# A change to a kernel

A Trainium2 kernel in Tile. Each change is traced through the code before it is run; then its result is given, and at the end why.

## The inputs

From the reference program:

~~~python
D_MODEL = 1024
BATCH = 1
SEQ = 4096
DEPTH = 2
DEC_BATCH = 8
DEC_SEQ = 16
PAST_LEN = 2048
CHUNK = 64
N_A_LAYERS = DEPTH // 2
N_B_LAYERS = DEPTH - N_A_LAYERS
D_RNN = D_MODEL
N_RG_BLOCKS = 4
RG_BLOCK = D_RNN // N_RG_BLOCKS
CONV_WIDTH = 4
RG_C = 8.0
N_HEADS = 16
HEAD_DIM = 64
N_KV_HEADS = 2
GROUP = N_HEADS // N_KV_HEADS
WINDOW = 128
WIN_CHUNKS = WINDOW // CHUNK
EPS = 1e-6
kernel_name = "yoco_rglru_swa_sink_stream_step"
_drawn_inputs = setup_inputs
def setup_inputs(seed: int = 0) -> dict:
    key = jax.random.key(seed)
    ks = iter(jax.random.split(key, 32))
    nrm = lambda shape, scale: jax.random.normal(next(ks), shape, jnp.float32) * scale
    f32 = jnp.float32
    kv_len = min(WINDOW, PAST_LEN)
    u = jax.random.uniform(next(ks), (N_A_LAYERS, D_RNN), f32, 0.9, 0.999)
    a_base = u ** (1.0 / RG_C)
    a_lambda = jnp.log(a_base) - jnp.log1p(-a_base)
    return {
        "x_prompt": nrm((BATCH, SEQ, D_MODEL), 1.0),
        "x_sample": nrm((DEC_BATCH, DEC_SEQ, D_MODEL), 1.0),
        "cache_k": nrm((DEC_BATCH, kv_len, N_KV_HEADS, HEAD_DIM), 1.0),
        "cache_v": nrm((DEC_BATCH, kv_len, N_KV_HEADS, HEAD_DIM), 1.0),
        "state_conv": nrm((N_A_LAYERS, DEC_BATCH, CONV_WIDTH - 1, D_RNN), 1.0),
        "state_rglru": nrm((N_A_LAYERS, DEC_BATCH, D_RNN), 0.5),
        "a_norm": 1.0 + nrm((N_A_LAYERS, D_MODEL), 0.02),
        "a_w_in": nrm((N_A_LAYERS, D_MODEL, 2 * D_RNN), D_MODEL ** -0.5),
        "a_conv_w": nrm((N_A_LAYERS, CONV_WIDTH, D_RNN), CONV_WIDTH ** -0.5),
        "a_conv_b": nrm((N_A_LAYERS, D_RNN), 0.02),
        "a_gate_a_w": nrm((N_A_LAYERS, N_RG_BLOCKS, RG_BLOCK, RG_BLOCK), RG_BLOCK ** -0.5),
        "a_gate_a_b": nrm((N_A_LAYERS, D_RNN), 0.02),
        "a_gate_x_w": nrm((N_A_LAYERS, N_RG_BLOCKS, RG_BLOCK, RG_BLOCK), RG_BLOCK ** -0.5),
        "a_gate_x_b": nrm((N_A_LAYERS, D_RNN), 0.02),
        "a_lambda": a_lambda,
        "a_w_out": nrm((N_A_LAYERS, D_RNN, D_MODEL), D_RNN ** -0.5),
        "kv_norm": 1.0 + nrm((D_MODEL,), 0.02),
        "w_kv": nrm((D_MODEL, 2 * N_KV_HEADS * HEAD_DIM), D_MODEL ** -0.5),
        "k_norm": 1.0 + nrm((HEAD_DIM,), 0.02),
        "b_norm": 1.0 + nrm((N_B_LAYERS, D_MODEL), 0.02),
        "b_w_in": nrm((N_B_LAYERS, D_MODEL, 2 * N_HEADS * HEAD_DIM), D_MODEL ** -0.5),
        "q_norm": 1.0 + nrm((N_B_LAYERS, HEAD_DIM), 0.02),
        "sinks": nrm((N_B_LAYERS, N_HEADS), 0.5),
        "b_w_out": nrm((N_B_LAYERS, N_HEADS * HEAD_DIM, D_MODEL), (N_HEADS * HEAD_DIM) ** -0.5),
    }
def setup_inputs(seed=0):
    import zlib
    import numpy as np
    out = dict(_drawn_inputs(seed))
    spreads = {}
    factors = {'a_norm': 2.806,
     'a_gate_a_b': 8.0,
     'a_gate_x_b': 7.769,
     'kv_norm': 2.813,
     'k_norm': 2.894,
     'b_norm': 8.0,
     'q_norm': 8.0,
     'sinks': 34.256}
    for name, (base, spread) in spreads.items():
        noise = np.random.default_rng([zlib.crc32(name.encode()), seed]).standard_normal(out[name].shape)
        drawn = base * np.exp(spread * noise) if base else spread * noise
        out[name] = __import__('jax').numpy.asarray(drawn.astype(out[name].dtype))
    for name, factor in factors.items():
        out[name] = (out[name] * factor).astype(out[name].dtype)
    return out
~~~

## The kernel

This version passes the check below. Parts that the changes do not touch are left out, as marked.

~~~python
# ... lines 1 to 4 stand in the diff
from concourse.masks import make_identity
from concourse._compat import with_exitstack
F16 = mybir.dt.float16
BF16 = mybir.dt.bfloat16
F32 = mybir.dt.float32
U32 = mybir.dt.uint32
I32 = mybir.dt.int32
AF = mybir.ActivationFunctionType
OP = mybir.AluOpType
AX = mybir.AxisListType.X
PSUM = bass.MemoryType.PSUM
DRAM = bass.MemoryType.DRAM
P = 128
KT = 8
NB = 256
NS = 128
EPS = 1e-6
XS = 64.0
V_AN, V_CW, V_CB, V_BA, V_BX, V_LAM, V_KN, V_BN, V_QN = 0, 1, 5, 6, 7, 8, 9, 10, 11
OGS = 2.0 ** -39 * (1 - 2.0 ** -9)
PASSES = ((0, 0), (0, 1), (1, 0))
class Env:
    def col(self):
        self.ncol = getattr(self, "ncol", 0) + 1
        return self.cols[:, self.ncol - 1:self.ncol]
def after(e, i):
    return e.tc.issue_after(getattr(i, "ins", i))
def bc(ap, n):
    return ap.unsqueeze(2).to_broadcast([ap.shape[0], ap.shape[1], n])
def pow2_floor(e, m, div, lo, tag):
    nc = e.nc
    p = e.sm.tile(list(m.shape), F32, name="p2" + tag)
    nc.vector.tensor_scalar(p, m, 1.0 / div, lo, op0=OP.mult, op1=OP.max)
    nc.vector.tensor_scalar(p.bitcast(U32), p.bitcast(U32), 0x7F800000, None, op0=OP.bitwise_and)
    return p
def rsqrt(e, v, scale, eps, tag):
    nc = e.nc
    w = list(v.shape)
    x = e.sm.tile(w, F32, name="rx" + tag)
    y = e.sm.tile(w, F32, name="ry" + tag)
    t = e.sm.tile(w, F32, name="rt" + tag)
    if isinstance(eps, float):
        nc.vector.tensor_scalar(x, v, scale, eps, op0=OP.mult, op1=OP.add)
    else:
        nc.vector.scalar_tensor_tensor(x, v, scale, eps, op0=OP.mult, op1=OP.add)
    nc.vector.tensor_scalar(t.bitcast(U32), x.bitcast(U32), 1, None, op0=OP.logical_shift_right)
    nc.vector.tensor_scalar(y.bitcast(I32), t.bitcast(I32), -1.0, float(0x5F3759DF), op0=OP.mult, op1=OP.add)
    nc.vector.tensor_scalar(x, x, -0.5, None, op0=OP.mult)
    for _ in range(3):
# ... lines 54 to 57 left out
def absmax_rows(e, mx, fac, tag):
    m1 = e.sm.tile([P, 1], F32, name="m1" + tag)
    e.nc.vector.tensor_tensor_reduce(mx, mx, fac, scale=1.0, scalar=2.0 ** -100, op0=OP.mult, op1=OP.max, accum_out=m1)
# ... lines 61 to 63 left out
    ps = e.ps_s.tile([P, 512], F32, name=e.t_pss)[:, :P]
    nc.tensor.matmul(ps, m1.to_broadcast([P, P]), e.ident, start=True, stop=True)
    m2 = e.sm.tile([P, 1], F32, name="m2" + tag)
    nc.vector.tensor_reduce(m2, ps, axis=AX, op=OP.max)
# ... lines 68 to 75 left out
class Prep:
# ... lines 77 to 91 left out
    def largest(self, pieces):
        e = self.e
        for i, (k, c0, c1) in enumerate(self.ranges):
# ... lines 95 to 100 left out
    def rest(self, ends):
        if isinstance(ends, list):
            for k, t in enumerate(ends):
# ... lines 104 to 115 left out
    def finish(self):
# ... lines 117 to 125 left out
        for i, (k, c0, c1) in enumerate(self.ranges[self.pool:], self.pool):
            r = self.raw[k][:, c0:c1]
            nc.gpsimd.tensor_tensor(r, r, gs[:, i:i + 1].to_broadcast([P, c1 - c0]), op=OP.mult)
        for i, (k, c0, c1) in enumerate(self.ranges):
            f, r = w[:, k].bitcast(F16), self.raw[k][:, c0:c1]
            hi, lo = f[:, c0:c1], f[:, wid + c0:wid + c1]
            if i < self.pool:
                nc.scalar.activation(hi, r, AF.Copy, scale=gs[:, i:i + 1])
                self.ready = nc.vector.scalar_tensor_tensor(lo, r, gs[:, i:i + 1], hi, op0=OP.mult, op1=OP.subtract)
            else:
                nc.scalar.activation(hi, r, AF.Copy)
                nc.gpsimd.tensor_tensor(lo, r, hi, op=OP.subtract)
        return s_, si
def part(w, k, a, c0, c1):
    n = w.shape[-1]
    return w[:, k].bitcast(F16)[:, a * n + c0:a * n + c1]
def prep_slot(e, slot, src, fac, facabs, ends, wid=512, pool=6, act=()):
    w = e.wp.tile([P, KT, wid], F32, name=f"w{slot}")
    p = Prep(e, w, src, [(k, 0, wid) for k in range(KT)], ends, pool, act)
    return p.factors(fac, facabs) if ends is not None else p
def rstd_of(e, a, b, out):
    nc = e.nc
    w = list(out.shape)
    x, y, t = (e.sm.tile(w, F32, name=f"r{c}n{w[1]}", bufs=2 if w[1] < 4 else 1) for c in "xyt")
    if b is None:
        nc.vector.tensor_scalar(x, a, 1024 * EPS, None, op0=OP.add)
    else:
        nc.vector.scalar_tensor_tensor(x, a, 1024 * EPS, b, op0=OP.add, op1=OP.add)
    nc.vector.tensor_scalar(t.bitcast(U32), x.bitcast(U32), 1, None, op0=OP.logical_shift_right)
    nc.vector.tensor_scalar(y.bitcast(I32), t.bitcast(I32), -1.0, float(0x5F3759DF + (11 << 23)), op0=OP.mult, op1=OP.add)
    nc.vector.tensor_scalar(x, x, -0.5 * 2.0 ** -22, None, op0=OP.mult)
    for i in range(3):
        nc.vector.tensor_tensor(t, y, y, op=OP.mult)
        nc.vector.tensor_tensor(t, t, x, op=OP.mult)
        last = nc.vector.scalar_tensor_tensor(out if i == 2 else y, t, 1.5, y, op0=OP.add, op1=OP.mult)
    return last
def pair_rows(e, x, r, hi, lo):
    e.nc.scalar.activation(hi, x, AF.Copy, scale=r)
    e.nc.vector.scalar_tensor_tensor(lo, x, r, hi, op0=OP.mult, op1=OP.subtract)
def squares(e, x, out):
    junk = e.tmp.tile([P, 512], BF16, name="junk", bufs=1)
    e.nc.scalar.activation(junk, x, AF.Square, accum_out=out)
def mm3(e, ps, w, x, ks, every=None):
    nc = e.nc
    for i, k in enumerate(ks):
        for j, (a, b) in enumerate(PASSES):
            nc.tensor.matmul(ps, w(k, a), x(k, b), start=(i == 0 and j == 0), stop=(i == len(ks) - 1 and j == 2))
        if (i + 1) % (every or (2 if ps.shape[-1] > NB else 4)) == 0:
            yield
def run(gen):
    for _ in gen:
        pass
def weave(gens, sides):
    i = 0
    for f in sides.get(0, ()):
        f()
    for g in gens:
        for _ in g:
            i += 1
            for f in sides.get(i, ()):
                f()
    return i
def dyn_scale(e, mx, tag):
    nc = e.nc
    with e.tc.high_priority():
        s, p = inv_scale(e, absmax_rows(e, mx, e.one8[:, 0:mx.shape[1]], tag), 13, tag)
    si = e.sm.tile([P, 1], F32, name="di" + tag)
    nc.vector.tensor_scalar(si, p, 2.0 ** -13 / XS, None, op0=OP.mult)
    return s, si
def a_weights_head(e):
    nc = e.nc
    v = e.vec
    work = e.tmp.tile([P, 2, NB], F32, name="tr", bufs=1).rearrange("p a b -> p (a b)")
    t, z, z2, acc = (work[:, KT * i:KT * i + KT] for i in range(4))
    lam = v[:, V_LAM]
    nc.scalar.activation(t, lam, AF.Abs)
    nc.scalar.activation(t, t, AF.Exp, scale=-1.0)
    nc.vector.tensor_scalar(z, t, 2.0, None, op0=OP.add)
    nc.vector.reciprocal(z, z)
    nc.vector.tensor_tensor(z, z, t, op=OP.mult)
    nc.vector.tensor_tensor(z2, z, z, op=OP.mult)
    nc.vector.tensor_scalar(acc, z2, 1.0 / 21, 1.0 / 19, op0=OP.mult, op1=OP.add)
    for d in (17, 15, 13, 11, 9, 7, 5, 3, 1):
        nc.vector.tensor_tensor(acc, acc, z2, op=OP.mult)
        nc.vector.tensor_scalar(acc, acc, 1.0 / d, None, op0=OP.add)
    nc.vector.tensor_tensor(acc, acc, z, op=OP.mult)
    nc.vector.tensor_scalar(t, lam, 0.0, None, op0=OP.min)
    nc.vector.scalar_tensor_tensor(t, acc, -2.0, t, op0=OP.mult, op1=OP.add)
    e.clh = e.keep.tile([P, KT], F32, name="clh")
    e.nclh = e.keep.tile([P, KT], F32, name="nclh")
    nc.vector.tensor_scalar(e.clh, t, 4.0, None, op0=OP.mult)
    nc.vector.tensor_scalar(e.nclh, t, -4.0, None, op0=OP.mult)
    e.hb = e.keep.tile([P, 2, KT], F32, name="hb")
    nc.vector.tensor_scalar(e.hb, v[:, V_BA:V_BX + 1], 0.5, None, op0=OP.mult)
    e.acw = e.keep.tile([P, KT], F32, name="acw")
    nc.vector.tensor_tensor(e.acw, e.vabs[:, V_CW], e.vabs[:, V_CW + 1], op=OP.add)
    for k in (2, 3):
        nc.vector.tensor_tensor(e.acw, e.acw, e.vabs[:, V_CW + k], op=OP.add)
    e.sstate = e.keep.tile([P, NB], F32, name="sstate")
    sc = e.sstate[:, 0:192].rearrange("p (j b t) -> p j b t", j=KT, b=8)
    nc.sync.dma_start(sc, e.ins["state_conv"])
    e.sconv = sc
# ... lines 228 to 287 left out
def a_pair_gates(e, p):
    nc = e.nc
    _, gi = e.prep[p][1].finish()
# ... lines 291 to 299 left out
class BlockA:
# ... lines 301 to 307 left out
    def load(self):
        e = self.e
        self.x = [e.tmp.tile([P, 1024], F32, name="xt", bufs=2) for _ in range(self.n // P)]
        for st, x in enumerate(self.x):
            e.load(x, self.src[st])
    def rstd(self):
# ... lines 314 to 317 left out
        for st, x in enumerate(self.x):
# ... lines 319 to 322 left out
    def norm(self):
        e, nc = self.e, self.e.nc
        self.xn = e.tmp.tile([P, 2, KT, NB], F16, name="xn", bufs=2)
        for st, x in enumerate(self.x):
            hi, lo = self.xp[st], e.tmp.tile([P, 1024], F16, name="xp", bufs=3)
            pair_rows(e, x, self.r[:, st:st + 1], hi, lo)
            for a, t in enumerate((hi, lo)):
                self.turned = nc.sync.dma_start_transpose(out=self.xn[:, a, :, st * P:(st + 1) * P], in_=t)
        self.mx = e.sm.tile([P, 4], F32, name="amax")
    def proj(self, p, half, mid=None):
        e, n = self.e, self.n
        W = e.wA[p]
        ps = e.ps_m.tile([P, 2, NB], F32, name="pm")[:, :, :n]
        for t in range(2):
# ... lines 337 to 339 left out
            run(mm3(e, ps[:, t], lambda k, a: part(W, k, a, c * P, c * P + P), lambda k, b: self.xn[:, b, k, :n],
                range(KT)))
        return ps
    def conv(self, p, mid=None):
        e, n, nc = self.e, self.n, self.e.nc
        if p == 0 and self.sample:
            hg = [e.tmp.tile([P, 512], F32, name="bw").rearrange("p (b c) -> p b c", b=4) for _ in range(2)]
# ... lines 347 to 380 left out
    def silu(self, p, mid=None):
# ... lines 382 to 384 left out
        act = nc.scalar.activation(v, pg, AF.Tanh, scale=e.sgate[p])
        e.anchor = nc.vector.scalar_tensor_tensor(v, v, 1.0, pg, op0=OP.add, op1=OP.mult), act
        self.st[p].append(v)
    def gates(self, p):
# ... lines 389 to 393 left out
        for w_, ps in enumerate((pr, pi)):
# ... lines 395 to 400 left out
        for t in range(2):
            j = 2 * p + t
            nc.scalar.activation(tr[:, t], pr[:, t], AF.Tanh, bias=e.hb[:, 0, j:j + 1], scale=e.sga[p])
            nc.scalar.activation(ti[:, t], pi[:, t], AF.Tanh, bias=e.hb[:, 1, j:j + 1], scale=e.sga[p])
            nc.scalar.activation(th[:, t], tr[:, t], AF.Tanh, bias=e.nclh[:, j:j + 1], scale=e.nclh[:, j:j + 1])
            nc.scalar.activation(a[:, t], tr[:, t], AF.Exp, bias=e.clh[:, j:j + 1], scale=e.clh[:, j:j + 1])
# ... lines 407 to 436 left out
    def split(self):
# ... lines 438 to 443 left out
        self.hl = h
        pair = lambda p, x: h[:, x, 2 * p:2 * p + 2, :n]
        for p in range(4):
            src = self.hg[p]
            hi, lo = (pair(p, x) for x in range(2))
            nc.scalar.activation(hi, src, AF.Copy, scale=s)
# ... lines 450 to 453 left out
    def out(self, u, each=False):
        e, nc, h = self.e, self.e.nc, self.hl
        st, o = divmod(u, 2)
        if st * P >= self.n:
            return
        ps = e.ps_m.tile([P, 512], F32, name="pm")
        W = e.wO[o]
        run(mm3(e, ps, lambda k, a: h[:, a, k, st * P:(st + 1) * P], lambda k, b: part(W, k, b, 0, 512), range(KT)))
        x = e.tmp.tile([P, 512], F32, name=e.t_res, bufs=e.b_res)
        with after(e, e.turned):
            e.load(x, self.src[st, :, 512 * o:512 * o + 512])
        dve = nc.vector.scalar_tensor_tensor(x, ps, self.inv[:, o:o + 1], x, op0=OP.mult, op1=OP.add)
        e.anchor = dve, e.anchor[1]
        e.store(e.x1[self.bi][st, :, 512 * o:512 * o + 512], x)
        if not u:
            self.ss1 = e.sm.tile([P, 2, 2], F32, name="ss1")
        squares(e, x, self.ss1[:, o, st:st + 1])
        self.xo.append((u, x))
        if u == 2 * self.n // P - 1 or (o and each):
            self.norm_out()
# ... lines 474 to 489 left out
def layer_a(e):
    bs = BlockA(e, -1)
    blocks = [BlockA(e, i) for i in range(e.nblk)]
    b0 = blocks[0]
    bs.load()
# ... lines 495 to 499 left out
    with e.tc.high_priority():
        bs.rstd()
        bs.norm()
    a_pair_load(e, 0)
    b0.load()
    a_weights_head(e)
    a_pair_in(e, 0)
    b0.rstd()
    b0.norm()
    with after(e, bs.turned):
        a_pair_gload(e, 0)
        a_pair_load(e, 1)
        a_pair_gload(e, 1)
    a_pair_gin(e, 0)
    for p in range(4):
        bs.conv(p)
        bs.silu(p)
        if p == 3:
            blocks[1].norm()
        if p:
            a_pair_gates(e, p)
        def mid():
            if p == 0:
                a_pair_gates(e, p)
            if p < 3:
                a_pair_in(e, p + 1)
        b0.conv(p, mid)
        if p < 3:
            with after(e, e.prep[p + 1][0].ready), after(e, b0.turned):
                if p < 2:
                    a_pair_load(e, p + 2)
                    a_pair_gload(e, p + 2)
                a_pair_gin(e, p + 1)
        if p:
            b0.gates(p - 1)
        b0.silu(p)
        if p == 0:
            blocks[1].load()
        elif p == 2:
            blocks[1].rstd()
        bs.gates(p)
    e.store(e.outs["s_conv"], e.sconv)
    e.store(e.outs["s_h"], e.sh0)
    e.turned = b0.turned
    with after(e, e.turned):
        a_out_load(e)
    prev = b0
    wb = b_weights(e)
    for i in range(1, e.nblk):
        b = blocks[i]
        nxt = blocks[i + 1] if i + 1 < e.nblk else None
        first, last = i == 1, nxt is None
        def step(scale=False):
            e.scale_ok = scale
            if i > 1:
                with after(e, e.anchor[0]), after(e, e.anchor[1]):
# ... lines 556 to 563 stand in the diff
            load_xn(e, -1, e.xs)
        b.conv(0, step)
        step()
        b.silu(0)
        if last:
            e.wQ.append(b_fetch(e, "q0", 0))
        step()
        prev.gates(3)
        if nxt:
            nxt.load()
            nxt.rstd()
        step()
        b.conv(1, step)
        step()
        b.silu(1)
        step(True)
        if last:
            e.wQ.append(b_fetch(e, "q1", 1))
        b.gates(0)
        if nxt:
            nxt.norm()
        step()
        b.conv(2, step)
        step()
        b.silu(2, None if first else prev.split)
        step()
        if first:
            a_out_finish(e)
        if last:
            e.wG.append(b_fetch(e, "g0", 2))
        b.gates(1)
        step()
        if last:
            e.wKV = b_fetch(e, "kv", "4a")
        if first:
            bs.split()
            b.conv(3)
            b.silu(3)
            prev.split()
            for o in range(2):
                bs.out(o)
            for o in range(4):
                prev.out(o)
            b.gates(2)
            cache_load(e)
        else:
            b.conv(3, step)
            step()
            for o in range(1 if last else 4):
                prev.out(o, last)
                step()
            if last:
                e.store(e.outs["p_conv"], e.hist)
            b.silu(3)
            step()
            if last:
                e.wG.append(b_fetch(e, "g1", 3))
                break
            b.gates(2)
            step()
            if i == 3:
                cache_max(e)
        prev = b
    b.gates(2)
    prev.out(1, True)
    b.gates(3)
    return prev, b
def cache_load(e):
    nc = e.nc
    mx = e.sm.tile([P, 3], F32, name="mxc", bufs=1)
    for i in range(3):
        t = e.tmp.tile([P, 1024], F32, name="xt", bufs=2)
        if i < 2:
            e.load(t.rearrange("p (b k) -> p b k", b=4), e.ins["cache_kT"][:, 4 * i:4 * i + 4])
        else:
            e.load(t.rearrange("p (b d) -> p b d", b=8), e.ins["cache_vT"])
        nc.vector.tensor_reduce(mx[:, i:i + 1], t, axis=AX, op=OP.max, apply_absolute_value=True)
    e.gqc, e.mk, e.mv = e.col(), e.col(), e.col()
    nc.vector.tensor_scalar(e.gqc, e.vec[:, V_QN, 0:1], 0.125, None, op0=OP.mult)
    gqa = e.sm.tile([P, 1], F32, name="gqa", bufs=1)
    nc.scalar.activation(gqa, e.gqc, AF.Abs)
    e.mc = [absmax_rows(e, mx[:, 0:2], gqa.to_broadcast([P, 2]), "c"), absmax_rows(e, mx[:, 2:3], e.one8[:, 0:1], "c")]
def cache_max(e):
    for c, m in zip((e.mk, e.mv), e.mc):
        e.nc.vector.tensor_scalar(c, absmax_all(e, m, "c"), 1.0 / XS, None, op0=OP.mult)
def b_eps(e, s, cols):
    nc = e.nc
    t = e.sm.tile([P, 1], F32, name="epst")
    nc.vector.tensor_scalar(t, s, XS, None, op0=OP.mult)
    nc.vector.tensor_tensor(t, t, t, op=OP.mult)
    nc.vector.tensor_scalar(t, t, EPS, None, op0=OP.mult)
    nc.vector.tensor_copy(cols, t.to_broadcast(list(cols.shape)))
def b_group(e, name, src, fac, facabs):
    nc = e.nc
    wid = src.shape[2]
    dst = e.dram.tile([P, KT, wid], F32, name=name)
    def piece(k):
        t = e.tmp.tile([P, 512], F32, name="bw")[:, :wid]
        e.load(t, src[:, k])
        return t
    mx = e.sm.tile([P, KT], F32, name="mx8", bufs=3)
    t = piece(0)
# ... lines 666 to 672 stand in the diff
    while not e.scale_ok:
        yield
    s, p = inv_scale(e, m1, 10, "w")
    gs = e.sm.tile([P, KT], F32, name="gs8")
    nc.vector.tensor_scalar(gs, fac, s, None, op0=OP.mult)
    s_, si = e.col(), e.col()
    nc.vector.tensor_copy(s_, s)
    nc.vector.tensor_scalar(si, p, 2.0 ** -10 / XS, None, op0=OP.mult)
    for k in range(KT):
        yield
        w = e.tmp.tile([P, 512], F32, name="bp", bufs=1)[:, :wid]
        hi, lo = (w.bitcast(F16)[:, a * wid:a * wid + wid] for a in range(2))
        nc.scalar.activation(hi, t, AF.Copy, scale=gs[:, k:k + 1])
        nc.vector.scalar_tensor_tensor(lo, t, gs[:, k:k + 1], hi, op0=OP.mult, op1=OP.subtract)
        yield
        e.store(dst[:, k], w)
        if k + 1 < KT:
            t = piece(k + 1)
    yield dst, s_, si
def b_quad(e, name, src, fac, facabs):
    nc = e.nc
    dst = e.dram.tile([8, P, 4, 512], F32, name=name)
    tile2 = lambda: e.tmp.tile([P, 512], F32, name="bw")
    def piece(i):
        t = tile2()
        e.load(t, src[i // KT][:, i % KT])
        return t
    mx = [e.sm.tile([P, KT], F32, name="mx8", bufs=3) for _ in range(2)]
    t = piece(0)
# ... lines 702 to 708 stand in the diff
    nc.vector.tensor_tensor(m1, m1, m2, op=OP.max)
    yield
    while not e.scale_ok:
        yield
    s, p = inv_scale(e, m1, 10, "w")
    gs = e.sm.tile([P, KT], F32, name="gs8")
    nc.vector.tensor_scalar(gs, fac, s, None, op0=OP.mult)
    s_, si = e.col(), e.col()
    nc.vector.tensor_copy(s_, s)
    nc.vector.tensor_scalar(si, p, 2.0 ** -10 / XS, None, op0=OP.mult)
    add = nc.gpsimd.tensor_tensor
    def pair(t, k, c, blocks):
        w = e.tmp.tile([P, 512], F32, name="bp", bufs=1).bitcast(F16).rearrange("p (a n) -> p a n", a=2)
        nc.scalar.activation(w[:, 0], t, AF.Copy)
        nc.vector.tensor_tensor(w[:, 1], t, w[:, 0], op=OP.subtract)
        for h, i in enumerate(blocks):
            d = dst[i].bitcast(F16)[:, k].rearrange("p (a n) -> p a n", a=2)
            e.store(d[:, :, 256 * c:256 * c + 256], w[:, :, 256 * h:256 * h + 256])
    for k in range(4):
        for c in range(2):
            xy = []
            for r in range(2):
                t = tile2()
                for o in range(2):
                    e.load(t[:, 256 * o:256 * o + 256], src[o][:, k + 4 * r, 256 * c:256 * c + 256])
                xy.append(t)
            yield
            for r, t in enumerate(xy):
                g = gs[:, k + 4 * r:k + 4 * r + 1].to_broadcast([P, 512])
                nc.gpsimd.tensor_tensor(t, t, g, op=OP.mult)
            x, y = xy
            pair(x, k, c, (0, 7))
            yield
            pair(y, k, c, (1, 6))
            yield
            (b11, b12), (b21, b22) = ((t[:, 0:256], t[:, 256:512]) for t in xy)
            add(b11, b12, b11, op=OP.subtract)
            add(b12, b22, b12, op=OP.subtract)
            add(b22, b22, b11, op=OP.subtract)
            add(b21, b21, b22, op=OP.subtract)
            pair(x, k, c, (4, 3))
            yield
            pair(y, k, c, (5, 2))
            yield
    yield dst, s_, si
class Ring:
    def __init__(self, e, slots, blocks, total):
        self.e, self.blocks, self.total, self.n = e, blocks, total, 0
        self.places = [w[:, 4 * h:4 * h + 4] for w in slots for h in range(2)]
        for i in (2, 3):
            self.load(i)
    def load(self, i):
        if i < self.total:
            self.e.load(self.places[i % 4], self.blocks[i % 7])
    def block(self):
        return self.places[self.n % 4]
    def next(self):
        self.n += 1
        self.load(self.n + 3)
PRODUCTS = ("xA11", "wA12", "xS2", "zS3", "xS1", "zA22", "xS4")
def strassen(e, A, x, inv, done):
    nc = e.nc
    mac = lambda t, ps: nc.vector.scalar_tensor_tensor(t, ps, inv, t, op0=OP.mult, op1=OP.add)
    banks = {}
    for i, (b, name) in enumerate((p[0], p[1:]) for p in PRODUCTS):
        first = b not in banks
        if first:
            banks[b] = e.ps_m.tile([P, 512], F32, name="pm")
        ps, W, a_ = banks[b], e.ring.block(), A[name]
        for k in range(4):
            for j, (a, c) in enumerate(PASSES):
                nc.tensor.matmul(ps, a_[:, a, k], part(W, k, c, 0, 512), start=first and k == 0 and j == 0,
                                 stop=k == 3 and j == 2,
                                 skip_group_check=True)
            if k == 1:
                yield
        e.ring.next()
        if i == 0:
            mac(x[0][0], ps)
        elif i == 1:
            mac(x[0][0], ps)
            done(0, 0)
        elif i == 2:
            u = e.big.tile([P, 1024], F32, name="xs")[:, 0:512]
            nc.scalar.activation(u, ps, AF.Copy, scale=inv)
            nc.gpsimd.tensor_tensor(x[1][0], x[1][0], u, op=OP.add)
        elif i == 3:
            mac(x[1][1], ps)
        elif i == 4:
            mac(x[1][1], ps)
            done(1, 1)
        elif i == 5:
            mac(x[1][0], ps)
            done(1, 0)
        else:
# ... lines 804 to 809 stand in the diff
    e.eps = e.keep.tile([P, 18], F32, name="epsqk")
    e.rf = e.keep.tile([P, KT], F32, name="rfo")
    e.bsg, e.sob = [], []
    e.ukv = e.col()
    def group(name, *a):
        for r in b_group(e, name, *a):
            if r is None:
                yield
        e.wb[name] = r[0]
        return r[1:]
    kn, bn = ((e.vec[:, v], e.vabs[:, v]) for v in (V_KN, V_BN))
    s, si = yield from group("kv", e.ins["w_kv"], *kn)
    nc.vector.tensor_scalar(e.ukv, si, 1.0 / XS, None, op0=OP.mult)
    b_eps(e, s, e.eps[:, 16:18])
    for g in range(2):
        s, si = yield from group(f"q{g}", e.ins["b_q"][g], *bn)
        b_eps(e, s, e.eps[:, 8 * g:8 * g + 8])
    for g in range(2):
        s, si = yield from group(f"g{g}", e.ins["b_gate"][g], *bn)
        t = e.col()
        nc.vector.tensor_scalar(t, si, 0.5 / XS, None, op0=OP.mult)
        e.bsg.append(t)
        nc.vector.tensor_scalar(e.rf[:, 4 * g:4 * g + 4], e.one8[:, 0:4], t, None, op0=OP.mult)
    for r in b_quad(e, "o", e.ins["b_w_out"], e.rf, e.rf):
        if r is None:
            yield
    e.wb["o"] = r[0]
    e.sob = [r[2], r[2]]
def b_fetch(e, name, slot):
    src = e.wb[name]
    w = e.wp.tile(list(src.shape), F32, name=f"w{slot}")
    for k in range(0, KT, 4):
        e.load(w[:, k:k + 4], src[:, k:k + 4])
    return w
def b_fetch_quad(e, name, o, slot):
    w = e.wp.tile([P, KT, 512], F32, name=f"w{slot}")
    for h, i in enumerate(((0, 1), (7, 6))[o]):
        e.load(w[:, 4 * h:4 * h + 4], e.wb[name][i])
    return w
def b_consts(e):
    nc = e.nc
    store = e.cst
    used = [0]
    def k(shape):
        n, a = 1, used[0]
        for d in shape[1:]:
            n *= d
# ... lines 857 to 914 left out
class BlockB:
    def __init__(self, e, bi, before=None):
# ... lines 917 to 919 left out
        self.V, self.Q, self.PT, self.hl, self.hs = {}, {}, {}, None, None
        self.kT = e.tmp.tile([P, 4, 384], F16, name="kT")
        self.ss, self.kf, self.qf = {}, {}, []
        self.before, self.after = before, None
# ... lines 924 to 939 left out
    def kv(self, st):
        e, nc = self.e, self.e.nc
        ps = e.ps_m.tile([P, 512], F32, name="pm")[:, :256]
        x = self.lhs(st)
        yield from mm3(e, ps, lambda k, b: x(k, b), lambda k, a: part(e.wKV, k, a, 0, 256), range(KT))
# ... lines 945 to 948 left out
        nc.scalar.activation(vt[:, 0], ps[:, 128:256], AF.Copy, scale=sc)
        nc.vector.scalar_tensor_tensor(vt[:, 1], ps[:, 128:256], sc, vt[:, 0], op0=OP.mult, op1=OP.subtract)
        if self.sample or self.last(st):
# ... lines 952 to 967 left out
    def last(self, st):
        return not self.sample and self.bi == self.e.nblk - 1 and st == 1
    def q(self, st, g):
        e, nc = self.e, self.e.nc
        ps = e.ps_m.tile([P, 512], F32, name="pm")
        x = self.lhs(st)
        yield from mm3(e, ps, lambda k, b: x(k, b), lambda k, a: part(e.wQ[g], k, a, 0, 512), range(KT))
# ... lines 975 to 982 left out
    def qk_norm(self, st):
# ... lines 984 to 988 left out
        if self.sample or self.last(st):
# ... lines 990 to 1024 left out
    def gate(self, p):
        e, n, nc = self.e, self.n, self.e.nc
        if p == 0:
            self.sg = e.big.tile([P, KT, NB], F32, name="hg")
        W = e.wG[p // 2]
        ps = e.ps_m.tile([P, 2, NB], F32, name="pm")[:, :, :n]
        for t in range(2):
            c = (p % 2) * 2 + t
            yield from mm3(e, ps[:, t], lambda k, a: part(W, k, a, c * P, c * P + P), lambda k, b: self.xn[:, k // 4, b, k % 4, :n],
                range(KT))
        sg = self.sg[:, 2 * p:2 * p + 2, :n]
        nc.scalar.activation(sg, ps, AF.Tanh, scale=e.bsg[p // 2])
        nc.vector.scalar_tensor_tensor(sg, sg, 1.0, ps, op0=OP.add, op1=OP.mult)
    def scores(self, st, c):
# ... lines 1039 to 1045 left out
        for g in range(2):
# ... lines 1047 to 1050 left out
            for j2 in (0, 2):
# ... lines 1052 to 1057 left out
                for y in range(2):
                    j = j2 + y
                    h = 4 * g + j
                    nc.vector.tensor_tensor_reduce(s_[:, y, lo:192], ps[:, y, lo:192], e.bias[:, lo:],
                                                   scale=e.nsf[:, h:h + 1], scalar=e.nsink[:, h:h + 1], op0=OP.add,
                                                   op1=OP.min, accum_out=negm[:, j:j + 1])
                    nc.scalar.activation(s_[:, y, lo:192], s_[:, y, lo:192], AF.Exp, bias=negm[:, j:j + 1], scale=-1.0,
                                         accum_out=den[:, j:j + 1])
                    ss.append(s_[:, y])
                if j2 == 0:
                    yield
# ... lines 1069 to 1072 left out
            for j in range(4):
                hi = ph[:, j, hi0:hi0 + 192]
                nc.scalar.activation(hi[:, lo:], ss[j][:, lo:192], AF.Copy, scale=ri[:, j:j + 1])
# ... lines 1076 to 1083 left out
            yield
    def values(self, st, c):
# ... lines 1086 to 1096 left out
        for i, (b, V) in enumerate(prods):
# ... lines 1098 to 1102 left out
    def split(self, q0, q1):
        e, nc = self.e, self.e.nc
        if self.hl is None:
            self.hl = e.big.tile([P, 4, 2, 4, P], F16, name="hghl")
        st, q = divmod(q0, P)
        q = slice(q, q + q1 - q0)
        def pair(hl, src):
            nc.scalar.activation(hl[:, :, 0, :, q], src, AF.Copy)
            for i in range(src.shape[1]):
                nc.gpsimd.tensor_tensor(hl[:, i, 1, :, q], src[:, i], hl[:, i, 0, :, q], op=OP.subtract)
        sg = self.sg.rearrange("p (h k) t -> p h k t", h=2)
        if st == 0:
            pair(self.hl[:, 0:2], sg[:, :, :, q])
            return
        if self.hs is None:
            self.hs = e.tmp.tile([P, 3, 2, 4, P], F16, name="hs", bufs=1)
# ... lines 1119 to 1125 left out
        pair(self.hl[:, 2:3], sg[:, 1:2, :, q0:q1])
        pair(self.hs, S[:, 1:4])
        pair(self.hl[:, 3:4], S[:, 0:1])
    def sample_scores(self, j):
# ... lines 1130 to 1136 left out
        for src, x0, x1, f in ((raw, 0, 256, e.fcs), (rv, 256, 384, e.vs)):
            nc.scalar.activation(c_[:, :, 0, x0:x1], src, AF.Copy, scale=f)
# ... lines 1139 to 1141 left out
        yield
        for x in range(2):
# ... lines 1144 to 1154 left out
            for g in range(2):
                nc.vector.tensor_tensor_reduce(s2[:, g], ps[:, g, 0:144], e.bias_s[:, g], scale=e.nsfs[:, g:g + 1],
                                               scalar=e.nsink_s[:, g:g + 1], op0=OP.add, op1=OP.min,
                                               accum_out=negm[:, g:g + 1])
                nc.scalar.activation(s2[:, g], s2[:, g], AF.Exp, bias=negm[:, g:g + 1], scale=-1.0, accum_out=den[:, g:g + 1])
            ri = softmax_inv(e, negm, e.nsink_s, den)
            for g in range(2):
                for x0, x1, h0, l0 in ((0, 128, 0, 128), (128, 144, 256 + 16 * (b % 4), 320 + 16 * (b % 4))):
                    w = x1 - x0
                    nc.scalar.activation(ph[:, 2 * x + g, h0:h0 + w], s2[:, g, x0:x1], AF.Copy, scale=ri[:, g:g + 1])
                    nc.vector.scalar_tensor_tensor(ph[:, 2 * x + g, l0:l0 + w], s2[:, g, x0:x1], ri[:, g:g + 1],
                                                   ph[:, 2 * x + g, h0:h0 + w], op0=OP.mult, op1=OP.subtract)
            yield
        pT = e.tmp.tile([P, 4, 3, P], F16, name="pT")
        nc.sync.dma_start_transpose(out=pT.rearrange("p a b c -> p (a b) c"), in_=ph.rearrange("p a b -> p (a b)"))
        self.PT[j] = pT, c_
        yield
    def sample_values(self, j):
        e, nc = self.e, self.e.nc
        vx = self.V[0][1]
        pT, c_ = self.PT.pop(j)
        if j % 2 == 0:
            self.po = e.ps_v.tile([P, 4, 128], F32, name="po")
        po = self.po
        for x in range(2):
            vc = lambda h, g: c_[:, x, h, 256 + 64 * g:320 + 64 * g]
            vn = lambda h, g: vx[:, (2 * j + x) // 4, h, 64 * g:64 * g + 64]
            prods = [(0, vc, 0), (0, vc, 1), (1, vc, 0), (2, vn, 0), (2, vn, 1)]
            for i, (blk, V, h) in enumerate(prods):
                for g in range(2):
                    nc.tensor.matmul(po[64 * g:64 * g + 64, 2 * (j % 2) + x], V(h, g), pT[:, 2 * x + g, blk], start=i == 0,
                                     stop=i == 4)
        if j % 2 == 0:
            return
        pv = po.rearrange("p b (i t) -> p b i t", t=16)
        for i in range(KT):
            og = self.sg[:, i, 32 * (j - 1):32 * (j + 1)].rearrange("p (b t) -> p b t", t=16)
            nc.vector.scalar_tensor_tensor(og, pv[:, :, i], OGS, og, op0=OP.mult, op1=OP.mult)
    def out(self, o):
        e, nc, hl = self.e, self.e.nc, self.hl
        ps = e.ps_m.tile([P, 512], F32, name="pm")
        W = e.wOb[o]
        yield from mm3(e, ps, lambda k, a: hl[:, k // 4, a, k % 4], lambda k, b: part(W, k, b, 0, 512), range(KT), 1)
        x = self.load_x(0, o)
        nc.vector.scalar_tensor_tensor(x, ps, e.oi[o][1], x, op0=OP.mult, op1=OP.add)
        e.store(e.outs["ys"][0, :, 512 * o:512 * o + 512], x)
    def out_all(self):
        e = self.e
        x = [[self.load_x(st, o) for o in range(2)] for st in range(2)]
        names = ("A11", "A12", "A22", "S1", "S2", "S3", "S4")
        A = {m: self.hl[:, i] if i < 4 else self.hs[:, i - 4] for i, m in enumerate(names)}
        done = lambda st, o: e.store(e.outs["yp"][self.bi][st, :, 512 * o:512 * o + 512], x[st][o])
        yield from strassen(e, A, x, e.oi[0][0], done)
def softmax_inv(e, negm, nsink, den):
    nc = e.nc
    w = list(den.shape)
    d = e.sm.tile(w, F32, name=f"d{w[1]}")
    r = e.sm.tile(w, F32, name=f"ri{w[1]}")
    nc.vector.tensor_tensor(d, negm, nsink, op=OP.subtract)
    nc.scalar.activation(d, d, AF.Exp)
    nc.vector.tensor_tensor(d, d, den, op=OP.add)
    nc.vector.tensor_scalar(d, d, 2.0 ** -10, None, op0=OP.mult)
    nc.vector.reciprocal(r, d)
    return r
def layer_b(e, prev, tail):
    with after(e, e.turned):
        e.store(e.outs["s_old"], e.ins["cache_tail"])
    e.cc0 = e.tmp.tile([P, 2, 2, 384], F16, name="cc0", bufs=1)
    bs = BlockB(e, -1)
    bs.xn = e.xs
    b0 = BlockB(e, 0)
    prev.out(2, True)
    prev.out(3, True)
    run(bs.q(0, 0))
    e.store(e.outs["p_h"], e.carry)
    run(bs.kv(0))
    tail.split()
    run(bs.q(0, 1))
    bs.qk_norm(0)
    e.wOb = []
    sc = [bs.sample_scores(j) for j in range(4)]
    step = lambda j, n=1: [next(sc[j]) for _ in range(n)]
    step(0)
    tail.out(0)
    run(bs.gate(0))
    b0.load_xn()
    tail.out(1)
    run(bs.gate(1))
    tail.out(2)
    e.wOb.append(b_fetch_quad(e, "o", 0, 5))
    step(0)
    step(1)
    run(bs.gate(2))
    step(0, 2)
    tail.out(3)
    e.wOb.append(b_fetch_quad(e, "o", 1, 6))
    step(1)
    run(bs.gate(3))
    step(1, 2)
    bs.sample_values(0)
    step(2)
    units = [(0, 0), (0, 1), (1, 0), (1, 1)]
    last, nxt = None, b0
    for i in range(e.nblk + 1):
        b = nxt
        nxt = BlockB(e, i + 1, b) if i + 1 < e.nblk else None
        sides = {}
        at = lambda i, f: sides.setdefault(i, []).append(f)
        def score_at(gen, first, step, n=4):
            for j in range(n):
                at(int(first + step * j), lambda: next(gen, None))
        def value_at(blk, u, pos):
            at(pos, lambda: blk.values(*u))
            at(pos, lambda: blk.split(P * u[0] + 64 * u[1], P * u[0] + 64 * u[1] + 64))
        if b is None:
            value_at(last, (1, 0), 0)
            value_at(last, (1, 1), 2)
            weave([last.out_all()], sides)
            break
        if last is not None:
            score_at(last.scores(1, 1), 0, 3)
            value_at(last, (1, 0), 8)
            value_at(last, (1, 1), 20)
        else:
            at(5, lambda: step(2))
            at(6, lambda: bs.sample_values(1))
            at(6, lambda: step(3))
            at(7, lambda: step(2, 2))
            at(10, lambda: step(3))
            at(12, lambda: step(3, 2))
            at(14, lambda: bs.sample_values(2))
# ... lines 1286 to 1292 stand in the diff
            for j, u in enumerate(units):
                score_at(b.scores(*u), 20 + 8 * j, 2)
            value_at(b, (0, 0), 38)
            value_at(b, (0, 1), 45)
        if nxt:
            at(2, nxt.load_xn)
# ... lines 1299 to 1306 stand in the diff
@with_exitstack
def tile_kernel(ctx, tc, ins, outs):
    nc = tc.nc
    e = Env()
    e.nc, e.tc, e.ins, e.outs = nc, tc, ins, outs
    e.nblk = ins["xp"].shape[0]
    pool = lambda name, bufs, **k: ctx.enter_context(tc.tile_pool(name=name, bufs=bufs, **k))
    e.keep = pool("keep", 1)
    e.sm = pool("sm", 2)
    e.wp = pool("wp", 1)
    e.big = pool("big", 1)
    e.dram = pool("dram", 1, space=DRAM)
    e.load = lambda o, i: nc.sync.dma_start(o, i)
    e.store = lambda o, i: nc.sync.dma_start(o, i)
    e.cols = e.keep.tile([P, 96], F32, name="cols")
    e.one8 = e.keep.tile([P, KT], F32, name="one8")
    nc.vector.memset(e.one8, 1.0)
    e.ident = e.keep.tile([P, P], F32, name="ident")
    make_identity(nc, e.ident)
    nc.vector.tensor_scalar(e.ident, e.ident, XS, None, op0=OP.mult)
    e.vec = e.keep.tile([P, 12, KT], F32, name="vec")
    nc.sync.dma_start(e.vec, ins["vecs"])
    e.cst = e.keep.tile([P, 1184], F32, name="cst")
    e.x1 = {b: e.dram.tile([2 if b >= 0 else 1, P, 1024], F32, name=f"x1_{b}") for b in range(-1, e.nblk)}
    e.xq = {b: e.dram.tile([2 if b >= 0 else 1, 2, P, 2, 512], F16, name=f"xq_{b}") for b in range(-1, e.nblk)}
    ctx.enter_context(tc.manual_schedule(engines={mybir.EngineType.PE}))
    with ExitStack() as a:
        e.t_res, e.b_res, e.t_pair, e.b_pair = "xr", 4, "xp", 3
        e.t_pss = "pss"
        e.tmp = a.enter_context(tc.tile_pool(name="tmpa", bufs=2))
        psum = lambda name, bufs: a.enter_context(tc.tile_pool(name=name, bufs=bufs, space=PSUM))
        e.ps_m, e.ps_g, e.ps_s = psum("psm", 5), psum("psg", 2), psum("pss", 1)
        prev, tail = layer_a(e)
    with ExitStack() as b:
        e.t_res, e.b_res, e.t_pair, e.b_pair = "xt", 4, "qh", 2
        e.t_pss = "po"
        e.tmp = b.enter_context(tc.tile_pool(name="tmpb", bufs=2, reuse_waits="tile"))
        psum = lambda name, bufs: b.enter_context(tc.tile_pool(name=name, bufs=bufs, space=PSUM, reuse_waits="tile"))
        e.ps_m, e.ps_a, e.ps_v = psum("psm", 4), psum("psa", 2), psum("psv", 2)
        e.ps_s = e.ps_v
        layer_b(e, prev, tail)
def pack(inputs):
    import numpy as np
    g = {k: np.asarray(v) for k, v in inputs.items()}
    c = np.ascontiguousarray
    r = {}
    xp = g["x_prompt"][0]
# ... lines 1354 to 1380 left out
    ps = f(16) * f(2) ** (np.arange(1, 17) // 2).astype(f)
# ... lines 1382 to 1397 left out
def unpack(o):
    import numpy as np
# ... lines 1400 to 1410 left out
def kernel(**inputs):
    import concourse.bacc as _bacc
    from concourse.bass_utils import run_bass_kernel_spmd as _run
# ... lines 1414 to 1423 left out
~~~

## The check

Each version is built for the chip and then run in the instruction-level simulator with its race detector on. The run must end, and the outputs must be finite and agree with the reference within bounds. A version can fail by a data race, a semaphore race, a deadlock, NaN or inf, wrong values, a read of memory that it has not written, or a refusal by the build. The simulator fills memory that was never written with NaN and refuses most reads of bytes that still belong to an earlier tile. Tile gives a tile its slot at its first write; tiles of one tag take their slots in the order in which the code first writes them, while other ready work may be reordered; a deadlock over slots is found when the kernel is built. The race detector takes semaphore waits and drains, with what follows from them, as order. Queue order serves between TensorE's matmuls and transposes, except in the row-tile case below; on another engine it does not order a compute instruction's write after an earlier compute instruction's read, whatever the distance. It also counts as data races, when nothing orders them, two engines on one PSUM bank and 32-partition quadrant, reads included; two matmuls from different row tiles of one tiling mode into one bank and quadrant; and two Pool instructions in which different Q7 cores both read or both write the same 16 partitions, the cores being counted from each operand's start partition. A wait on an engine's compute instruction covers its earlier compute instructions. Most reads of SBUF or PSUM bytes last written under another tensor's name are refused, padding included.

## Change 1, to the kernel above

~~~diff
--- before.py
+++ after.py
@@ -1,4 +1,5 @@
 from contextlib import ExitStack
+from itertools import chain
 import concourse.bass as bass
 import concourse.tile as tile
 from concourse import mybir
@@ -556,8 +557,7 @@
                     next(wb, None)
         if last:
             e.scale_ok = True
-            left = sum(1 for _ in wb)
-            print("LEFT", left)
+            print("LEFT", sum(1 for _ in wb))
             e.wQ, e.wG = [], []
             b_consts(e)
             e.xs = e.big.tile([P, 1024], F32, name="xs").bitcast(F16).rearrange("p (o a k t) -> p o a k t", o=2, a=2, k=4)
@@ -666,7 +666,6 @@
     for k in range(KT):
         yield
         nc.vector.tensor_reduce(mx[:, k:k + 1], t, axis=AX, op=OP.max, apply_absolute_value=True)
-        yield
         t = piece((k + 1) % KT)
     m1 = absmax_rows(e, mx, facabs, "w")
     yield
@@ -702,7 +701,6 @@
     for i in range(2 * KT):
         yield
         nc.vector.tensor_reduce(mx[i // KT][:, i % KT:i % KT + 1], t, axis=AX, op=OP.max, apply_absolute_value=True)
-        yield
         if i + 1 < 2 * KT:
             t = piece(i + 1)
     m1, m2 = (absmax_rows(e, m, facabs, "w") for m in mx)
@@ -804,6 +802,15 @@
             mac(x[0][1], ps)
             done(0, 1)
         yield
+def in_turn(a, b):
+    gens = [a, b]
+    while gens:
+        for g in list(gens):
+            for _ in range(2):
+                if next(g, 0) == 0:
+                    gens.remove(g)
+                    break
+                yield
 def b_weights(e):
     nc = e.nc
     e.wb = {}
@@ -1286,7 +1293,7 @@
             at(19, lambda: bs.sample_values(3))
         if nxt:
             for j, u in enumerate(units[:3]):
-                score_at(b.scores(*u), 22 + (10 if last else 8) * j, 2.5 if last else 2)
+                score_at(b.scores(*u), *((24 + 9 * j, 2.25) if last else (22 + 8 * j, 2)))
             value_at(b, (0, 0), 40)
             value_at(b, (0, 1), 50)
         else:
@@ -1299,8 +1306,11 @@
         dense = [b.kv(0), b.kv(1)] + [b.q(st, g) for st in range(2) for g in range(2)]
         if last is None:
             at(19, lambda: bs.split(0, NS))
-        out = [last.out_all()] if last else [bs.out(o) for o in range(2)]
-        weave(dense + [b.gate(p) for p in range(4)] + out, sides)
+        gates = chain(*[b.gate(p) for p in range(4)])
+        if last:
+            weave(dense + [in_turn(gates, last.out_all())], sides)
+        else:
+            weave(dense + [gates, bs.out(0), bs.out(1)], sides)
         if last is None:
             e.ring = Ring(e, e.wOb, e.wb["o"], 7 * e.nblk)
         last = b
~~~

### Trace

1. The diff by hunk.
 - Import: `chain` is added.
 - `layer_a`: the leftover count of `wb` is printed without the name `left`.
 - `b_group`: one `yield` goes between the `tensor_reduce` and the next `piece` (tag "bw").
 - `b_quad`: the same `yield` goes.
 - `in_turn` is new: it takes two pulls from each generator alternately.
 - Scores positions when `last` is set: 24 + 9j step 2.25 instead of 22 + 10j step 2.5.
 - The final weave: with `last`, `gates` and `last.out_all()` alternate instead of running one after the other. This touches PSUM tag "pm", the `sg` tile of tag "hg" and the `hl` tile of tag "hghl". The lines `value_at(b, (0, 0), 40)` and `value_at(b, (0, 1), 50)`, and 38 and 45 in the branch without `nxt`, are unchanged.

2. Import and print. `sum(1 for _ in wb)` still drains the generator, and nothing printed reads `left` afterwards. These are harmless.

3. Removed yields. Does loading a piece right after the reduce lose an order? `piece` makes a new "bw" tile, and its load must wait for the release of the slot's earlier tile, which Tile derives from that tile's accessors. A yield never carried a wait. The generator merely advances faster per `next(wb, None)`. The gate `while not e.scale_ok: yield` still stands before `inv_scale`, and the drain at `last` still precedes `b_fetch`. In `b_quad`, `mx` and `m1` are filled in the same order as before. No fault appears here.

4. `in_turn` mechanics. `next(g, 0) == 0` must be false on a live yield. `mm3` and `strassen` yield None, and `None == 0` is False. On exhaustion the default 0 removes the generator and breaks without yielding. It iterates over `list(gens)`, so the removal is safe. Every inner yield becomes one outer yield.

5. Yield counts.
 - `kv`: `ps` is 256 wide, not above NB, so every 4 of 8 ks, giving 2 yields; two calls give 4.
 - `q`: 512 wide, every 2, giving 4 yields; four calls give 16.
 - Dense therefore yields at least 20. The omitted lines of `kv` and `q` could only add.
 - `gate`: `ps[:, t]` is 256 wide, 2 yields per `t`, 4 per gate, 16 in all.
 - `strassen`: one yield at k == 1 and one at the end of each of 7 products, giving 14.
 - The total is 50 before and after, so position 50 is still reached.

6. Where gates now end. Before the change gates held trips 21 to 36, and the last gate's `activation` into `sg` was issued on the pull for trip 37, ahead of position 38 or 40. Now gates take trips 21, 22, then 25, 26, then 29, 30, 33, 34, 37, 38, 41, 42, 45, 46, 49, 50. `out_all` takes 23, 24, up to 47, 48. Gate 0 has trips 21, 22, 25, 26, and its `sg` write is issued on the pull for 29. Gate 1 ends with 34, and its write comes on the pull for 37. Gate 2 has 37, 38, 41, 42, and its write comes on the pull for 45. Gate 3 ends at 50, and its write comes after position 50.

7. Question: does anything read `sg` of block `b` before trip 45? At position 40, `value_at` issues `blk.values(0, 0)` and then `blk.split(0, 64)`. The deciding lines of `values` are left out, but `split` is printed: `sg = self.sg.rearrange("p (h k) t -> p h k t", h=2)`, and for `st == 0`, `pair(self.hl[:, 0:2], sg[:, :, :, q])`. That takes both h and all four k, so all eight columns of `sg`, tokens 0 to 63. `pair` begins with `nc.scalar.activation(hl[:, :, 0, :, q], src, AF.Copy)`.

8. What those bytes hold at trip 40. `self.sg = e.big.tile([P, KT, NB], ..., name="hg")` is a new tile for each block. Only `sg[:, 0:2]` and `sg[:, 2:4]` have been written, by gates 0 and 1. Columns 4 to 7 are written by gates 2 and 3, whose instructions are traced later. Tile tracks dependencies from instructions already traced, so the read at trip 40 has no gate write as producer for those columns. The later gate writes become writes after this read, ordered behind it. Rescheduling cannot put them in front. `big` has `bufs=1`, so the slot's columns 4 to 7 were last written under an earlier "hg" tile, such as block 0's `sg` when the loop is at i = 1. That is a read of another tile's data.

9. Is this branch met? At i = 0, `last` is None and the old sequence runs: gates end at 36, before 40. At i = 1, `last` is set, `in_turn` runs, and position 40 (or 38 if there is no `nxt`) comes long before gates 2 and 3. Extra dense yields would only push gates later. The fault recurs for every later block, and the read at position 50 or 45 also lacks gate 3.

10. PSUM "pm" slots under the interleave. The order of first writes is gate 0, x, w, gate 1, z, gate 2, gate 3. Banks x and z stay open until products 6 and 5. At gate 3 the tiles still live are x, z and perhaps gate 2, so one of four slots remains. Slots come from a free pool, so x being held does not block its neighbours. Could gate tiles disturb the accumulation in x? The Trainium skill's PSUM page says `first_mm` clears only its own 2 KiB bank, and live tiles never share one, so no.

11. `hl` overlap. `b.split` at 40 first writes a new "hghl" tile while `out_all` reads the old one until product 6. It must wait for the release, and the remaining PE work of `out_all` needs at most four pm slots, so no cycle shows. The old order had the same overlap, with products running until 50.

12. Score positions. `scores(0, 0)` falls at 24, 26, 28, 30, and `(0, 1)` at 33, 35, 37, 39, both before the values that pop them at 40 and 50. `int(first + step * j)` gives whole trips, so no position is skipped.

13. Weighing. Steps 3, 4, 10, 11 and 12 show no fault. Steps 7 and 8 show a read certain on every schedule: `split` copies four of eight `sg` columns before their gates' `sg` writes are traced. The run is expected to be stopped at block 1 by the refused read of bytes that belong to an earlier "hg" tile. Wrong values would be the result only if that refusal did not come first.

Verdict before the run: it reads memory that it has not written, or goes out of bounds (chance of passing: 4 in 100).

### Result

The version read memory that it had not written, or went out of bounds.

~~~text
RuntimeError: Attempt to read data for sbuf tensor hg_18585 (id: 1759) accessed memory that's potentially conflicting with
  - hg_17623 (line 1035, id: 1650)
~~~

## Trying a fix

Steps 7 to 9 found this: hg_18585 is the new `sg`, hg_17623 (id 1650) the earlier one; line 1035 is its `e.big.tile` line in `gate`. All gate writes must be traced before the first `value_at`; weighting `in_turn` towards gates supplies that and keeps the interleave.

~~~diff
--- before.py
+++ after.py
@@ -807,5 +807,5 @@
     while gens:
         for g in list(gens):
-            for _ in range(2):
+            for _ in range(5 if g is a else 1):
                 if next(g, 0) == 0:
                     gens.remove(g)
@@ -1300,5 +1300,5 @@
             for j, u in enumerate(units):
                 score_at(b.scores(*u), 20 + 8 * j, 2)
-            value_at(b, (0, 0), 38)
+            value_at(b, (0, 0), 40)
             value_at(b, (0, 1), 45)
         if nxt:
~~~

Gates take trips 21-25, 27-31, 33-37 and 39; the pull for 40 exhausts them, tracing gate 3's write before position 40. `out_all` takes 26, 32, 38, then 40-50, so from trip 40 it matches the passing order. Three risks remain: the margin is nil if a left-out dense line yields; four "pm" slots must carry the early x bank; without `nxt`, one more score pull precedes the values. All look small. Chance of passing: 85 in 100.

The patched version passed the check.

The pass bears out the cause. The patch cures the fault: all gate writes are traced by position 40. It gives up the even alternation: three `out_all` trips run among the gates, eleven follow them. No hunk was tested alone, and the patched version was not run on a chip.

## Why change 1 failed

The deciding rule is in the check above: most reads of bytes that still belong to an earlier tile are refused. Before the change, the place of the gates in the weave protected `split`: they ran unbroken, so gate 3's write was issued on the pull for 37, ahead of 38 and 40. By the code a chip would be harmed: it would use what the earlier tile left in those columns (not run).

The trace in hindsight. The forecast before the run was right. Steps 6 to 8 decided it: the trip count against position 40 and the eight-column read. That the earlier tile is block 0's `sg` stays likely.

Step 9 is false in "comes long before gates 2 and 3": gate 2's matmuls start on the pull for 37, before 38 and 40; its `sg` write waits until the pull for 45. Step 8 slips in the same way in "whose instructions are traced later": for gate 2 that holds of the `sg` write, not of its first matmuls.

Step 11 is false in "reads the old one until product 6" if products are counted from 0, as in step 10: `xS4`, product 6, reads `self.hs`, and the last reader of `hl` is product 5, `zA22`.

Step 7 leaves `values` open, as its lines are not printed. The message does not name the reading line, so the refused read may also be one in `values`, which is called just before `split`; either way it is a read of `sg` before gates 2 and 3 have written it. Step 10 is too sure in counting z as still live at gate 3: `zA22` and its `mac` are issued by trip 44, before gate 3's first matmul on the pull for 45, so z, like gate 2, is only perhaps live there. A deadlock over slots is found when the kernel is built, and the refused read was reported by the simulator after that, so the failing version has no such deadlock, as steps 10 and 11 conclude.

To carry over. When generators woven by a trip count are interleaved differently, recount the trip at which each producer's last write is issued, including code after its final yield, and compare it with every fixed position that reads the tile.
